# A change to a kernel

A Trainium2 kernel in raw Bass for eight cores. Each change is traced through the code before it is run; then its result is given, and at the end why.

## The inputs

From the reference program:

~~~python
D_MODEL = 1024
BATCH = 2
SEQ = 8192
DEPTH = 1
BLOCK = 128
N_META = 16
N_LEAD = BLOCK
FIRST_VALID = N_LEAD - N_META
HEAD_DIM = 64
BRANCH_WIDTH = D_MODEL // 2
N_BRANCH = 2
SB_HEADS = BRANCH_WIDTH // HEAD_DIM
SW_HEADS = BRANCH_WIDTH // HEAD_DIM
SW_KV_HEADS = 2
SW_GROUP = SW_HEADS // SW_KV_HEADS
SW_KV_WIDTH = SW_KV_HEADS * HEAD_DIM
WINDOW = 128
N_BUCKETS = 32
MAX_DISTANCE = 128
RMS_EPS = 1e-6
SPLIT_SIZES = (
    BRANCH_WIDTH, BRANCH_WIDTH, BRANCH_WIDTH, BRANCH_WIDTH,
    BRANCH_WIDTH, SW_KV_WIDTH, SW_KV_WIDTH, BRANCH_WIDTH,
    N_BRANCH * D_MODEL,
)
PROJ_WIDTH = sum(SPLIT_SIZES)
SPLIT_POINTS = tuple(int(i) for i in np.cumsum(SPLIT_SIZES)[:-1])
def setup_inputs(seed: int = 0) -> dict:
    key = jax.random.key(seed)
    ks = jax.random.split(key, 11)
    f32 = jnp.float32
    x = jax.random.normal(ks[0], (BATCH, SEQ, D_MODEL), f32)
    meta = jax.random.normal(ks[1], (N_META, D_MODEL), f32)
    rel_bias = 0.5 * jax.random.normal(ks[2], (N_BUCKETS, SW_HEADS), f32)
    norm_w = 1.0 + 0.05 * jax.random.normal(ks[3], (DEPTH, D_MODEL), f32)
    w_in = jax.random.normal(ks[4], (DEPTH, D_MODEL, PROJ_WIDTH), f32) * D_MODEL ** -0.5
    q_gain = 1.0 + 0.05 * jax.random.normal(ks[5], (DEPTH, HEAD_DIM), f32)
    k_gain = 1.0 + 0.05 * jax.random.normal(ks[6], (DEPTH, HEAD_DIM), f32)
    sinks = 0.5 * jax.random.normal(ks[7], (DEPTH, SW_HEADS), f32)
    w_branch = jax.random.normal(ks[8], (DEPTH, N_BRANCH, BRANCH_WIDTH, D_MODEL), f32) * BRANCH_WIDTH ** -0.5
    w_out = jax.random.normal(ks[9], (DEPTH, D_MODEL, D_MODEL), f32) * D_MODEL ** -0.5
    return {"x": x, "meta": meta, "rel_bias": rel_bias, "norm_w": norm_w, "w_in": w_in,
            "q_gain": q_gain, "k_gain": k_gain, "sinks": sinks, "w_branch": w_branch,
            "w_out": w_out}
~~~

## The kernel

This version passes the check below. Parts that the changes do not touch are left out, as marked.

~~~python
import contextlib
import numpy as np
import ml_dtypes
import concourse.bass as bass
import concourse.mybir as mybir
from concourse.bass_utils import run_bass_kernel_spmd
F32 = mybir.dt.float32
BF16 = mybir.dt.bfloat16
AF = mybir.ActivationFunctionType
ALU = mybir.AluOpType
D = 1024
SEQ = 8192
LP = SEQ + 128
NBLK = LP // 128
NOWN = 16
TOWN = NOWN * 128
EPS = 1e-6
NEG = -30000.0
# ... lines 19 to 21 left out
def kc_view(t, n):
    return t.rearrange("p (kc c) -> p kc c", kc=n)
def build_program():
    nc = bass.Bass("TRN2", target_bir_lowering=False)
    dt = nc.dram_tensor
    T = Ctx()
    T.hT = dt("hT", [D, LP], F32, kind="ExternalInput").ap()
    T.hTo = dt("hTo", [D, TOWN], F32, kind="ExternalInput").ap()
    T.hTs = dt("hTs", [D, TOWN], F32, kind="ExternalInput").ap()
    T.xo = dt("xo", [TOWN, D], F32, kind="ExternalInput").ap()
    T.w_in = dt("w_in", [D, 5376], F32, kind="ExternalInput").ap()
    T.w_br = dt("w_br", [1024, D], F32, kind="ExternalInput").ap()
    T.w_out = dt("w_out", [D, D], F32, kind="ExternalInput").ap()
    T.nw = dt("nw", [128, 8], F32, kind="ExternalInput").ap()
    T.gains = dt("gains", [128, 2], F32, kind="ExternalInput").ap()
    T.sinkP = dt("sinkP", [128, 4], F32, kind="ExternalInput").ap()
# ... lines 38 to 44 stand in the diff
    T.qt_d = dt("qt_d", [4, 128, TOWN], BF16, kind="Internal").ap()
    T.qh_d = dt("qh_d", [4, 128, TOWN], BF16, kind="Internal").ap()
    T.kh_d = dt("kh_d", [2, 128, 2 * TOWN], BF16, kind="Internal").ap()
    T.vb_d = dt("vb_d", [128, 32 * 128], BF16, kind="Internal").ap()
    T.zas_d = dt("zas_d", [4, 128, TOWN], BF16, kind="Internal").ap()
    T.zbs_d = dt("zbs_d", [4, 128, TOWN], BF16, kind="Internal").ap()
    T.g_d = dt("g_d", [16, 128, TOWN], BF16, kind="Internal").ap()
    T.oa_d = dt("oa_d", [4, 128, TOWN], BF16, kind="Internal").ap()
    T.ob_d = dt("ob_d", [4, 128, TOWN], BF16, kind="Internal").ap()
    with contextlib.ExitStack() as gst, nc.allow_low_precision(reason="bf16 matmul operands by design"):
        T.sem = lambda name: gst.enter_context(nc.semaphore(name))
        phase1(nc, T)
        phase_sb(nc, T)
        phase_swa(nc, T)
        phase4(nc, T)
    return nc
def mm_group(pe, out, pairs):
    n = len(pairs)
    ins = None
    for i, (l, r) in enumerate(pairs):
        ins = pe.matmul(out, lhsT=l, rhs=r, start=(i == 0), stop=(i == n - 1))
    return ins
def phase1(nc, T):
    with contextlib.ExitStack() as st:
        sb = lambda name, shape, dtype: st.enter_context(nc.sbuf_tensor(name, shape, dtype))
        pt = lambda name, shape, dtype: st.enter_context(nc.psum_tensor(name, shape, dtype))
        cb = sb("cb", [128, 1024], BF16)
# ... lines 72 to 79 left out
        R = sb("R", [128, 2, 512], F32)
# ... lines 81 to 101 left out
        ld_cb, ld_nw, ld_gt = T.sem("ld_cb"), T.sem("ld_nw"), T.sem("ld_gt")
        ld_xs = [T.sem("ld_xs%d" % i) for i in range(2)]
        ld_w = [T.sem("ld_w%d" % i) for i in range(2)]
        gq_rdy, eps_rdy = T.sem("gq_rdy"), T.sem("eps_rdy")
        sq_rdy, psr_rdy, rl_rdy, r_rdy, xw_rdy = (T.sem(n) for n in ("sq_rdy", "psr_rdy", "rl_rdy", "r_rdy", "xw_rdy"))
        w_rdy = T.sem("w_rdy")
        grp_rdy, ev_dve, ev_act = T.sem("grp_rdy"), T.sem("ev_dve"), T.sem("ev_act")
        sq2_rdy, psn_rdy, exl_rdy, ex_rdy, nrm_rdy = (T.sem(n) for n in ("sq2_rdy", "psn_rdy", "exl_rdy", "ex_rdy", "nrm_rdy"))
        st_k = [[T.sem("st_k%d%d" % (i, pp)) for pp in range(4)] for i in range(2)]
        st_v = [T.sem("st_v%d" % i) for i in range(2)]
        st_fo = [T.sem("st_fo%d" % i) for i in range(2)]
        st_vb = [T.sem("st_vb%d" % i) for i in range(2)]
# ... lines 114 to 176 left out
        def sync_prog(e):
            def load_x(c):
# ... lines 179 to 183 left out
                e.dma_start(out=prep_view(xs, c), in_=src.rearrange("(kc p) t -> p kc t", p=128)[:, :, t0:t0 + n]).then_inc(ld_xs[pbuf[c]], 16)
            def load_w(i):
                col0, n = wloads[i]
                if i >= 2:
                    e.wait_ge(w_rdy, i - 1)
                e.dma_start(out=kc_view(wst[:, i % 2, 0:8 * n], 8),
                            in_=T.w_in.rearrange("(kc p) c -> p kc c", p=128)[:, :, col0:col0 + n]).then_inc(ld_w[i % 2], 16)
            e.dma_start(out=cb[:], in_=T.cst[:, :]).then_inc(ld_cb, 16)
# ... lines 192 to 204 left out
            for b in range(2):
                e.wait_ge(st_k[b][0], 16 * ((9 if b == 0 else 8) + 8))
                for pp in range(1, 4):
                    e.wait_ge(st_k[b][pp], 16 * (9 if b == 0 else 8))
# ... lines 209 to 211 left out
        def pool_prog(e):
            for ci in range(17):
                src, t0, n = preps[ci]
                b = ci % 2
                for pp in range(4):
                    e.wait_ge(ev_dve, evno[grp[("K", ci, pp)]])
                    e.dma_start(out=T.kt_d[pp, :, t0:t0 + n], in_=kto[:, b, pp * 512:pp * 512 + n]).then_inc(st_k[b][pp], 16)
                nb, blk0 = n // 128, t0 // 128
# ... lines 220 to 229 left out
            for tile in range(2):
                for tq in range(4):
                    for g in range(2):
                        m = nrm[("KB", tile, tq, g)]
                        e.wait_ge(nrm_rdy, m + 1)
                        c0 = tile * TOWN + tq * 512
                        e.dma_start(out=T.kh_d[g, :, c0:c0 + 512], in_=kto[:, m % 2, 0:512]).then_inc(st_k[m % 2][0], 16)
                    vb_b = (tile * 4 + tq) % 2
                    s0 = (tile * 16 + tq * 4) * 128
# ... lines 239 to 306 left out
        def dve_prog(e):
            def norm_x(c):
# ... lines 309 to 313 left out
                if c < 17 and p is not None:
                    nbp = preps[p][2] // 128
                    e.wait_ge(grp_rdy, grp[("V", p, nbp - 1)] + 1)
# ... lines 317 to 320 left out
                ins = None
                for kc in range(8):
                    ins = e.scalar_tensor_tensor(out=xv[:, kc, :], in0=xsv[:, kc, :], scalar=nwt[:, kc:kc + 1], in1=R[:, pbuf[c], 0:n],
                                                 op0=ALU.mult, op1=ALU.mult)
                ins.then_inc(xw_rdy, 1)
            def cast_w(i, dsts):
                n = wloads[i][1]
                e.wait_ge(ld_w[i % 2], 16 * (i // 2 + 1))
                ins = None
                for d in dsts:
                    ins = e.tensor_copy(out=d, in_=kc_view(wst[:, i % 2, 0:8 * n], 8))
                ins.then_inc(w_rdy, 1)
# ... lines 333 to 354 left out
            for ci in range(17):
                n = preps[ci][2]
                for pp in range(4):
                    i = grp[("K", ci, pp)]
                    if ci >= 2:
                        e.wait_ge(st_k[ci % 2][pp], 16 * (ci // 2))
                    e.wait_ge(grp_rdy, i + 1)
                    e.tensor_copy(out=kto[:, ci % 2, pp * 512:pp * 512 + n], in_=ps[:, i % 2, 0:n]).then_inc(ev_dve, 1)
# ... lines 363 to 391 left out
            for tile in range(2):
                for tq in range(4):
                    if tile == 0 and tq + 1 < 4:
                        norm_x(22 + tq)
                    for g in range(2):
# ... lines 397 to 399 left out
                        m0 = m - nrm[("KB", 0, 0, 0)]
                        e.wait_ge(st_k[m % 2][0], 16 * ((9 if m % 2 == 0 else 8) + m0 // 2))
                        if m0 == 0:
                            for b in range(2):
                                for pp in range(1, 4):
                                    e.wait_ge(st_k[b][pp], 16 * (9 if b == 0 else 8))
# ... lines 406 to 413 left out
        def act_prog(e):
            def rms_x(c):
# ... lines 416 to 425 left out
                e.activation(out=Rl[:, 0:n], in_=psr[:, 0:n], func=AF.Ln, bias=epsb[:, 0:1], scale=1.0 / D).then_inc(rl_rdy, 1)
# ... lines 427 to 429 left out
                e.activation(out=R[:, b, 0:n], in_=Rl[:, 0:n], func=AF.Exp, scale=-0.5).then_inc(r_rdy, 1)
            def head_rstd(key):
# ... lines 432 to 442 left out
                e.activation(out=ex[:, b, :], in_=ex[:, b, :], func=AF.Exp, scale=-0.5).then_inc(ex_rdy, 1)
# ... lines 444 to 456 left out
            for fi in range(NF):
                for tq in range(4):
# ... lines 459 to 462 left out
                    elif feats[fi][0] in ("silu", "sig"):
# ... lines 464 to 466 left out
                        e.activation(out=fo[:, fi % 2, tq * 512:(tq + 1) * 512], in_=ps[:, i % 2, :],
                                     func=AF.Sigmoid if feats[fi][0] == "sig" else AF.Silu).then_inc(ev_act, 1)
            rms_x(21)
            for tile in range(2):
                for tq in range(4):
                    if tile == 0 and tq + 1 < 4:
                        rms_x(22 + tq)
                    for g in range(2):
                        head_rstd(("KB", tile, tq, g))
        with nc.Block() as block:
            block.sync(sync_prog)
            block.gpsimd(pool_prog)
            block.tensor(pe_prog)
            block.vector(dve_prog)
            block.scalar(act_prog)
# ... lines 482 to 734 stand in the diff
            block.tensor(pe_prog)
            block.vector(dve_prog)
            block.scalar(act_prog)
def phase_swa(nc, T):
    with contextlib.ExitStack() as st:
        sb = lambda name, shape, dtype: st.enter_context(nc.sbuf_tensor(name, shape, dtype))
        pt = lambda name, shape, dtype: st.enter_context(nc.psum_tensor(name, shape, dtype))
        cb = sb("w_cb", [128, 1024], BF16)
        QH = sb("w_QH", [128, 8, TOWN], BF16)
        KH = sb("w_KH", [128, 2, 2 * TOWN], BF16)
        VB = sb("w_VB", [128, 32 * 128], BF16)
        BM = sb("w_BM", [128, 2, 2048], F32)
        swt = sb("w_swt", [128, 512], F32)
        sk = sb("w_sk", [128, 4], F32)
        esk = sb("w_esk", [128, 4], F32)
# ... lines 750 to 752 left out
        ObT = sb("w_ObT", [128, 4, TOWN], BF16)
        lg = pt("w_lg", [128, 2, 1024], F32)
        OD = pt("w_OD", [128, 2, 512], F32)
        ones64 = cb[:, 384:448]
        units = [(k, g) for k in range(NOWN) for g in range(2)]
        NU = len(units)
        ld_c3, qhz_rdy, ld_qh, ld_kh, ld_vb, ld_sw, ld_sk = (T.sem("w_" + n) for n in ("ld_c3", "qhz_rdy", "ld_qh", "ld_kh", "ld_vb", "ld_sw", "ld_sk"))
        ld_bm = [T.sem("w_ld_bm%d" % i) for i in range(2)]
        esk_rdy, bm_rdy, lg_rdy, lgs_rdy, p_rdy, od_rdy, den_rdy, dnl_rdy, dnr_rdy, ob_rdy, st_ob = (T.sem("w_" + n) for n in (
            "esk_rdy", "bm_rdy", "lg_rdy", "lgs_rdy", "p_rdy", "od_rdy", "den_rdy", "dnl_rdy", "dnr_rdy", "ob_rdy", "st_ob"))
        def sync_prog(e):
            e.dma_start(out=cb[:], in_=T.cst[:, :]).then_inc(ld_c3, 16)
            e.wait_ge(qhz_rdy, 1)
            for pq in range(4):
                for rh in range(2):
                    e.dma_start(out=QH[rh * 64:(rh + 1) * 64, pq * 2 + rh, :], in_=T.qh_d[pq, rh * 64:(rh + 1) * 64, :]).then_inc(ld_qh, 16)
# ... lines 769 to 776 left out
            for pq in range(4):
                e.dma_start(out=T.ob_d[pq], in_=ObT[:, pq, :]).then_inc(st_ob, 16)
            e.wait_ge(st_ob, 16 * 4)
        def pe_prog(e):
            def logits(ui):
# ... lines 782 to 785 left out
                ins = None
                for hl in range(4):
                    h = 4 * g + hl
                    for tile in range(2):
                        ins = e.matmul(lg[:, lb, (hl * 2 + tile) * 128:(hl * 2 + tile + 1) * 128],
                                       lhsT=KH[:, g, tile * TOWN + k * 128:tile * TOWN + (k + 1) * 128],
                                       rhs=QH[:, h, k * 128:(k + 1) * 128], start=True, stop=True)
                ins.then_inc(lg_rdy, 1)
            def values(ui):
                k, g = units[ui]
                lb = ui % 2
                e.wait_ge(p_rdy, ui + 1)
                if ui >= 2:
                    e.wait_ge(ob_rdy, ui - 1)
                ins = None
                for hl in range(4):
                    pql, rh = hl // 2, hl % 2
                    for tile in range(2):
                        slot = tile * 16 + k
                        rhs = P[:, lb, (hl * 2 + tile) * 128:(hl * 2 + tile + 1) * 128]
                        e.matmul(OD[rh * 64:(rh + 1) * 64, lb, pql * 128:(pql + 1) * 128],
                                 lhsT=VB[:, slot * 128 + g * 64:slot * 128 + (g + 1) * 64], rhs=rhs,
                                 start=(tile == 0 and pql == 0), stop=True, tile_position=(0, rh * 64), skip_group_check=True)
                        ins = e.matmul(OD[rh * 64:(rh + 1) * 64, lb, 256 + pql * 128:256 + (pql + 1) * 128], lhsT=ones64, rhs=rhs,
                                       start=False, stop=True, tile_position=(0, rh * 64), skip_group_check=True)
                ins.then_inc(od_rdy, 1)
# ... lines 812 to 821 left out
        def dve_prog(e):
            def add_bias(ui):
# ... lines 824 to 828 left out
                e.tensor_tensor(out=lgs[:, lb, :], in0=lg[:, lb, :], in1=BM[:, 1 if k == 0 else 0, g * 1024:(g + 1) * 1024], op=ALU.add).then_inc(lgs_rdy, 1)
            e.memset(QH[:], 0.0).then_inc(qhz_rdy, 1)
            e.wait_ge(ld_sw, 16)
            for var in range(2):
                e.wait_ge(ld_bm[var], 16)
                ins = None
                for h in range(8):
                    ins = e.tensor_tensor(out=BM[:, var, h * 256:(h + 1) * 256], in0=BM[:, var, h * 256:(h + 1) * 256],
                                          in1=swt[:, var * 256:(var + 1) * 256], op=ALU.add)
                ins.then_inc(bm_rdy, 1)
# ... lines 839 to 841 left out
            for ui in range(NU):
# ... lines 843 to 849 left out
                ins = None
                for pql in range(2):
                    ins = e.tensor_scalar(out=dn[:, lb, pql * 128:(pql + 1) * 128], in0=OD[:, lb, 256 + pql * 128:256 + (pql + 1) * 128],
                                          scalar1=esk[:, 2 * g + pql:2 * g + pql + 1], scalar2=None, op0=ALU.add)
                ins.then_inc(den_rdy, 1)
                e.wait_ge(dnr_rdy, ui + 1)
                for pql in range(2):
                    ins = e.tensor_tensor(out=ObT[:, 2 * g + pql, k * 128:(k + 1) * 128], in0=OD[:, lb, pql * 128:(pql + 1) * 128],
                                          in1=dn[:, lb, pql * 128:(pql + 1) * 128], op=ALU.mult)
                ins.then_inc(ob_rdy, 1)
        def act_prog(e):
            def expo(ui):
# ... lines 862 to 865 left out
                e.activation(out=P[:, lb, :], in_=lgs[:, lb, :], func=AF.Exp).then_inc(p_rdy, 1)
            e.wait_ge(ld_sk, 16)
            e.activation(out=esk[:], in_=sk[:], func=AF.Exp).then_inc(esk_rdy, 1)
            expo(0)
            for ui in range(NU):
# ... lines 871 to 876 left out
                e.activation(out=dn[:, lb, :], in_=dn[:, lb, :], func=AF.Exp, scale=-1.0).then_inc(dnr_rdy, 1)
# ... lines 878 to 882 left out
def phase4(nc, T):
    with contextlib.ExitStack() as st:
        sb = lambda name, shape, dtype: st.enter_context(nc.sbuf_tensor(name, shape, dtype))
        pt = lambda name, shape, dtype: st.enter_context(nc.psum_tensor(name, shape, dtype))
# ... lines 887 to 897 left out
        py = pt("f_py", [128, 4, 512], F32)
# ... lines 899 to 901 left out
        ld_w4 = [T.sem("f_ld_w%d" % i) for i in range(2)]
        w4_rdy, br_rdy, y_rdy, m1_rdy, m2_rdy, mg_rdy, o_rdy, ot_rdy = (T.sem("f_" + n) for n in (
            "w4_rdy", "br_rdy", "y_rdy", "m1_rdy", "m2_rdy", "mg_rdy", "o_rdy", "ot_rdy"))
        ld_oz = [T.sem("f_ld_oz%d" % i) for i in range(2)]
        ld_gg = [T.sem("f_ld_gg%d" % i) for i in range(2)]
        ld_xt = [T.sem("f_ld_xt%d" % i) for i in range(2)]
        st_out = [T.sem("f_st_out%d" % i) for i in range(2)]
# ... lines 909 to 933 left out
        def pool_prog(e):
            for tq in range(4):
# ... lines 936 to 941 left out
                for dc in range(8):
# ... lines 943 to 946 left out
                    e.tensor_tensor(out=mgv[:, dc, :], in0=m1[:, dc % 2, :], in1=m2[:, dc % 2, :], op=ALU.add).then_inc(mg_rdy, 1)
        def pe_prog(e):
            e.wait_ge(w4_rdy, 4)
            for tq in range(4):
                brv, mgv = view(br, tq, 8), view(mg, tq, 8)
                e.wait_ge(br_rdy, tq + 1)
                for dc in range(8):
                    n = 8 * tq + dc
                    for brn in range(2):
                        if n >= 2:
                            e.wait_ge(m1_rdy if brn == 0 else m2_rdy, n - 1)
                        mm_group(e, py[:, (dc % 2) * 2 + brn, :],
                                 [(Wbv[:, brn * 4 + cc, dc * 128:(dc + 1) * 128], brv[:, brn * 4 + cc, :]) for cc in range(4)]).then_inc(y_rdy, 1)
# ... lines 960 to 968 left out
        def dve_prog(e):
# ... lines 970 to 973 left out
            for tq in range(4):
# ... lines 975 to 987 left out
                for tb in range(4):
                    for eh in range(2):
                        n = 8 * tq + tb * 2 + eh
                        e.wait_ge(o_rdy, n + 1)
                        e.tensor_tensor(out=xtv[:, tb, eh * 512:(eh + 1) * 512], in0=po[:, n % 2, :], in1=xtv[:, tb, eh * 512:(eh + 1) * 512], op=ALU.add).then_inc(ot_rdy, 1)
# ... lines 993 to 1010 left out
def host_prep(x, meta, rel_bias, norm_w, w_in, q_gain, k_gain, sinks, w_branch, w_out):
    f32 = np.float32
    x = np.asarray(x, f32)
    B = x.shape[0]
    hTs_b = []
# ... lines 1016 to 1027 left out
    for pq in range(4):
        sinkP[0:64, pq] = sk[2 * pq]
        sinkP[64:128, pq] = sk[2 * pq + 1]
    s_i = np.arange(128)[:, None]
    t_i = np.arange(128)[None, :]
    rel0 = 128 + t_i - s_i
    rel1 = t_i - s_i
    rb = np.asarray(rel_bias, f32)
    biasG = np.zeros((128, 8, 2, 128), f32)
    for h in range(8):
        biasG[:, h, 0, :] = rb[_t5_buckets(rel0), h]
        biasG[:, h, 1, :] = rb[_t5_buckets(rel1), h]
    vis0 = (rel0 < 128)
    vis1 = (rel1 >= 0)
    swm_gen = np.stack([np.where(vis0, 0.0, NEG), np.where(vis1, 0.0, NEG)], axis=1).astype(f32)
    cst = np.zeros((128, 1024), f32)
    jj = np.arange(128)[:, None]
    ss = np.arange(128)[None, :]
    cst[:, 0:128] = np.eye(128)
    cst[:, 128:256] = np.where(jj >= ss, -1.0, 0.0)
    cst[:, 256:384] = np.where(jj < ss, -1.0, 0.0)
    cst[:, 384:512] = 1.0
    cst[:, 512:576] = 1.0
    cst[:, 640 + 64:768] = 1.0
# ... lines 1052 to 1082 stand in the diff
    nc = build_program()
    res = run_bass_kernel_spmd(nc, in_maps, core_ids=list(range(8)))
    B = 2
    outp = np.zeros((B, SEQ, D), np.float32)
    for c in range(8):
        b, j = c // 4, c % 4
        o = np.asarray(res.results[c]["out"], np.float32)
        for k in range(NOWN):
            n = 4 * k + 1 + j
            outp[b, (n - 1) * 128:n * 128] = o[k * 128:(k + 1) * 128]
    return outp
~~~

## The check

Each version is built for the chip and then run in the instruction-level simulator with its race detector on. The run must end, and the outputs must be finite and agree with the reference within bounds. A version can fail by a data race, a semaphore race, a deadlock, NaN or inf, wrong values, a read of memory that it has not written, or a refusal by the build. The simulator fills memory that was never written with NaN and refuses most reads of bytes that still belong to an earlier tile.

## Change 1, to the kernel above

~~~diff
--- before.py
+++ after.py
@@ -38,7 +38,7 @@
     T.biasG = dt("biasG", [128, 2048], F32, kind="ExternalInput").ap()
     T.swm = dt("swm", [128, 512], F32, kind="ExternalInput").ap()
     T.cst = dt("cst", [128, 1024], BF16, kind="ExternalInput").ap()
-    T.sbm = dt("sbm", [128, 9 * 1024], BF16, kind="ExternalInput").ap()
+    T.cst2 = dt("cst2", [128, 512], BF16, kind="ExternalInput").ap()
     T.out = dt("out", [TOWN, D], F32, kind="ExternalOutput").ap()
     T.kt_d = dt("kt_d", [4, 128, LP], BF16, kind="Internal").ap()
     T.v_d = dt("v_d", [128, NBLK * 512], BF16, kind="Internal").ap()
@@ -482,253 +482,303 @@
 def phase_sb(nc, T):
     with contextlib.ExitStack() as st:
         sb = lambda name, shape, dtype: st.enter_context(nc.sbuf_tensor(name, shape, dtype))
-        pt = lambda name, shape, dtype: st.enter_context(nc.psum_tensor(name, shape, dtype))
-        NB = 4
-        NR = 5
-        NZ = 4
+        NBMAX = 25
+        RS = 26
+        NK = 8
+        NV = 3
         cb = sb("b_cb", [128, 1024], BF16)
-        mb = sb("b_mb", [128, 9 * 1024], BF16)
-        KTr = sb("b_KTr", [128, NR, 2 * NB * 128], BF16)
-        Vr = sb("b_Vr", [128, NR, NB * 256], BF16)
-        QT = sb("b_QT", [128, 8, TOWN], BF16)
-        zs = sb("b_zs", [128, NZ, NB * 1024], F32)
-        Lp = sb("b_Lp", [128, 3, NB * 1024], BF16)
-        W = sb("b_W", [128, 3, NB * 1024], BF16)
-        oo = sb("b_oo", [128, 2, 512], BF16)
-        zA = pt("b_zA", [128, 2, 1024], F32)
-        B = pt("b_B", [128, 1024], F32)
-        O2 = pt("b_O", [128, 2, 512], F32)
+        cs2 = sb("b_cs2", [128, 512], BF16)
+        QT = sb("b_QT", [128, 4, TOWN], BF16)
+        KT = sb("b_KT", [128, NK, 4 * 512], BF16)
+        V = sb("b_V", [128, NV, 4 * 512], BF16)
+        LW = sb("b_LW", [128, RS, 2048], BF16)
+        CS = sb("b_CS", [128, NBMAX, 512], BF16)
+        base = sb("b_base", [128, 512], F32)
+        Oacc = sb("b_Oacc", [128, 1024], F32)
+        oo = sb("b_oo", [128, 2, 1024], BF16)
+        warm = sb("b_warm", [128, 2], F32)
+        Z = st.enter_context(nc.psum_tensor("b_Z", [128, 8 * 512], F32))
         ident = cb[:, 0:128]
         negTri = cb[:, 128:256]
-        negRest = cb[:, 256:384]
-        ld_c2, ld_mb, qz_rdy, ld_q = T.sem("ld_c2"), T.sem("ld_mb"), T.sem("qz_rdy"), T.sem("ld_q")
-        ld_k = [T.sem("ld_k%d" % i) for i in range(NR)]
-        ld_v = [T.sem("ld_v%d" % i) for i in range(NR)]
-        z_rdy, zs_rdy, lp_rdy, tri_rdy, rest_rdy, arg_rdy, w_rdy, av_rdy, oo_rdy = (T.sem("b_" + n) for n in (
-            "z_rdy", "zs_rdy", "lp_rdy", "tri_rdy", "rest_rdy", "arg_rdy", "w_rdy", "av_rdy", "oo_rdy"))
-        st_oa = [[T.sem("st_oa%d%d" % (i, c)) for c in range(2)] for i in range(2)]
+        ind = cs2[:, 0:32]
+        negOnes = cs2[:, 128:256]
+        diag2 = cs2[:, 256:512]
+        O = Z[:, 4 * 512:6 * 512]
+        C = Z[:, 6 * 512:7 * 512]
+        ld_c2, ld_q = T.sem("ld_c2"), T.sem("ld_q")
+        ld_k = [T.sem("ld_k%d" % i) for i in range(NK)]
+        ld_v = [T.sem("ld_v%d" % i) for i in range(NV)]
+        za_rdy, lp_rdy, fold_rdy, cs_rdy, base_rdy, arg_rdy, w_rdy, av_rdy, oacc_rdy, oo_rdy = (T.sem("b_" + n) for n in (
+            "za_rdy", "lp_rdy", "fold_rdy", "cs_rdy", "base_rdy", "arg_rdy", "w_rdy", "av_rdy", "oacc_rdy", "oo_rdy"))
+        st_oa = [T.sem("st_oa%d" % i) for i in range(2)]
         steps = []
-        for hf in range(2):
-            for ip in range(8):
-                for kb in range(8 * ip + 8, -1, -1):
-                    act = [1] if kb > 8 * ip + 4 else [0, 1]
-                    kr = kb - (8 * ip + 1)
-                    mt = kr if kr >= 0 else (8 if kb == 0 else None)
-                    first = {c: (kb == (8 * ip + 8 if c == 1 else 8 * ip + 4)) for c in act}
-                    steps.append(dict(hf=hf, ip=ip, kb=kb, act=act, mt=mt, first=first, last=(kb == 0)))
         batches = []
-        for si, stp in enumerate(steps):
-            f0 = steps[batches[-1][0]] if batches else None
-            if batches and len(batches[-1]) < NB and f0["hf"] == stp["hf"] and f0["ip"] == stp["ip"] and f0["act"] == stp["act"]:
-                batches[-1].append(si)
-            else:
-                batches.append([si])
+        for ip in range(8):
+            n = 8 * ip + 9
+            parts = -(-n // NBMAX)
+            sizes = [n // parts + (1 if i < n % parts else 0) for i in range(parts)]
+            kb = n - 1
+            for pi, sz in enumerate(sizes):
+                bt = dict(ip=ip, s0=len(steps), n=sz, first=(pi == 0), last=(pi == parts - 1))
+                for i in range(sz):
+                    steps.append(dict(ip=ip, kb=kb, b=len(batches), i=i, half=(kb > 8 * ip + 4),
+                                      diag=(1 if kb == 8 * ip + 8 else 0 if kb == 8 * ip + 4 else None)))
+                    kb -= 1
+                batches.append(bt)
         nbt = len(batches)
-        place = {}
-        for bi, bt in enumerate(batches):
-            for j, si in enumerate(bt):
-                place[si] = (bi, j)
-        pair = {}
-        for si, stp in enumerate(steps):
-            for c in stp["act"]:
-                pair[(si, c)] = len(pair) + 1
-        pairs_of_batch = [pair[(bt[-1], steps[bt[-1]]["act"][-1])] for bt in batches]
-        unit = [stp["hf"] * 8 + stp["ip"] for stp in steps]
-        def bview(t, slot, bi):
-            bt = batches[bi]
-            lo, hi = (512, 1024) if steps[bt[0]]["act"] == [1] else (0, 1024)
-            return t[:, slot, :].rearrange("p (j c) -> p j c", c=1024)[:, 0:len(bt), lo:hi]
-        def kblock(si):
-            bi, j = place[si]
-            return steps[si]["kb"] - steps[batches[bi][-1]]["kb"]
+        chunks = []
+        for b, bt in enumerate(batches):
+            for i0 in range(0, bt["n"], 4):
+                m = min(4, bt["n"] - i0)
+                s0 = bt["s0"] + i0
+                for s in range(s0, s0 + m):
+                    steps[s]["chunk"] = len(chunks)
+                    steps[s]["j"] = steps[s]["kb"] - steps[s0 + m - 1]["kb"]
+                chunks.append(dict(b=b, s0=s0, m=m, lo=steps[s0 + m - 1]["kb"], end=s0 + m))
+        chunks_of = [[c for c in range(len(chunks)) if chunks[c]["b"] == b] for b in range(nbt)]
+        cs_no, base_no = {}, {}
+        for s, stp in enumerate(steps):
+            if not (stp["i"] == 0 and batches[stp["b"]]["first"]):
+                cs_no[s] = len(cs_no) + 1
+        for b, bt in enumerate(batches):
+            if not bt["last"]:
+                base_no[b] = len(base_no) + 1
+        fold_no = {}
+        for s, stp in enumerate(steps):
+            if stp["kb"] > 0:
+                fold_no[s] = len(fold_no) + 1
+        oacc_no = {}
+        for b, bt in enumerate(batches):
+            if not bt["last"]:
+                oacc_no[b] = len(oacc_no) + 1
+        def cols(t, nb, half):
+            if half:
+                return t.rearrange("p (m c t) -> p m c t", c=2, t=128)[:, :, 1, :]
+            return t
+        def first_pass_bank(x):
+            return Z[:, x * 1024:(x + 1) * 1024]
+        def second_pass_banks(s):
+            h = steps[s]["i"] % 2
+            return Z[:, h * 2048:(h + 1) * 2048]
         vsrc = T.v_d.rearrange("p (blk c) -> p blk c", c=512)
         def sync_prog(e):
-            def load_kv(bi):
-                bt = batches[bi]
-                hf = steps[bt[0]]["hf"]
-                kb_lo, kb_hi = steps[bt[-1]]["kb"], steps[bt[0]]["kb"]
-                nj = kb_hi - kb_lo + 1
-                slot = bi % NR
-                if bi >= NR:
-                    e.wait_ge(av_rdy, batches[bi - NR][-1] + 1)
-                e.dma_start(out=KTr[:, slot, :].rearrange("p (g t) -> p g t", g=2)[:, :, 0:nj * 128],
-                            in_=T.kt_d[2 * hf:2 * hf + 2, :, kb_lo * 128:(kb_hi + 1) * 128].rearrange("g p t -> p g t")).then_inc(ld_k[slot], 16)
-                e.dma_start(out=Vr[:, slot, 0:nj * 256].rearrange("p (j c) -> p j c", c=256),
-                            in_=vsrc[:, kb_lo:kb_hi + 1, hf * 256:(hf + 1) * 256]).then_inc(ld_v[slot], 16)
+            def load_k(c):
+                ch, slot = chunks[c], c % NK
+                if c >= NK:
+                    e.wait_ge(arg_rdy, chunks[c - NK]["end"])
+                e.dma_start(out=KT[:, slot, :].rearrange("p (g t) -> p g t", g=4)[:, :, 0:ch["m"] * 128],
+                            in_=T.kt_d[:, :, ch["lo"] * 128:(ch["lo"] + ch["m"]) * 128].rearrange("g p t -> p g t")).then_inc(ld_k[slot], 16)
+            def load_v(c):
+                ch, slot = chunks[c], c % NV
+                if c >= NV:
+                    e.wait_ge(av_rdy, chunks[c - NV]["end"])
+                e.dma_start(out=V[:, slot, 0:ch["m"] * 512].rearrange("p (j c) -> p j c", c=512),
+                            in_=vsrc[:, ch["lo"]:ch["lo"] + ch["m"], :]).then_inc(ld_v[slot], 16)
             e.dma_start(out=cb[:], in_=T.cst[:, :]).then_inc(ld_c2, 16)
-            for mt in range(3):
-                e.dma_start(out=mb[:, mt * 3072:(mt + 1) * 3072], in_=T.sbm[:, mt * 3072:(mt + 1) * 3072]).then_inc(ld_mb, 16)
-            e.wait_ge(qz_rdy, 1)
+            e.dma_start(out=cs2[:], in_=T.cst2[:, :]).then_inc(ld_c2, 16)
             for g in range(4):
-                for rh in range(2):
-                    e.dma_start(out=QT[rh * 64:(rh + 1) * 64, g * 2 + rh, :], in_=T.qt_d[g, rh * 64:(rh + 1) * 64, :]).then_inc(ld_q, 16)
-            for bi in range(nbt):
-                load_kv(bi)
+                e.dma_start(out=QT[:, g, :], in_=T.qt_d[g, :, :]).then_inc(ld_q, 16)
+            for b in range(nbt + 1):
+                kc = chunks_of[b] if b < nbt else []
+                vc = chunks_of[b - 1] if b >= 1 else []
+                for i in range(max(len(kc), len(vc))):
+                    if i < len(kc):
+                        load_k(kc[i])
+                    if i < len(vc):
+                        load_v(vc[i])
             for ob in range(2):
-                for c in range(2):
-                    e.wait_ge(st_oa[ob][c], 16 * 8)
+                e.wait_ge(st_oa[ob], 16 * 4)
         def pool_prog(e):
-            for hf in range(2):
-                for ip in range(8):
-                    un = hf * 8 + ip
-                    e.wait_ge(oo_rdy, un + 1)
-                    for c in range(2):
-                        k = 2 * ip + c
-                        e.dma_start(out=T.oa_d[2 * hf:2 * hf + 2, :, k * 128:(k + 1) * 128].rearrange("g p t -> p g t"),
-                                    in_=oo[:, un % 2, c * 256:(c + 1) * 256].rearrange("p (g t) -> p g t", g=2)).then_inc(st_oa[un % 2][c], 16)
+            for ip in range(8):
+                e.wait_ge(oo_rdy, ip + 1)
+                e.dma_start(out=T.oa_d[:, :, 2 * ip * 128:(2 * ip + 2) * 128].rearrange("g p t -> p g t"),
+                            in_=oo[:, ip % 2, :].rearrange("p (g t) -> p g t", g=4)).then_inc(st_oa[ip % 2], 16)
         def pe_prog(e):
-            def scores(si):
-                stp = steps[si]
-                zb = si % 2
-                bi, j = place[si]
-                slot, jb = bi % NR, kblock(si)
-                if j == 0:
-                    e.wait_ge(ld_k[slot], 16 * (bi // NR + 1))
-                if si >= 2:
-                    e.wait_ge(zs_rdy, si - 1)
+            def scores(s, z, x):
+                stp = steps[s]
+                slot, j = stp["chunk"] % NK, stp["j"]
+                q0 = 2 * stp["ip"] * 128
                 ins = None
-                for c in stp["act"]:
-                    k = 2 * stp["ip"] + c
-                    for hl in range(4):
-                        pp, rh = hl // 2, hl % 2
-                        qi = (stp["hf"] * 2 + pp) * 2 + rh
-                        ins = e.matmul(zA[:, zb, c * 512 + hl * 128:c * 512 + (hl + 1) * 128],
-                                       lhsT=KTr[:, slot, pp * NB * 128 + jb * 128:pp * NB * 128 + (jb + 1) * 128],
-                                       rhs=QT[:, qi, k * 128:(k + 1) * 128], start=(hl == 0), stop=True, skip_group_check=True)
-                    if stp["mt"] is not None:
-                        m0 = stp["mt"] * 1024 + c * 512
-                        ins = e.matmul(zA[:, zb, c * 512:(c + 1) * 512], lhsT=ident, rhs=mb[:, m0:m0 + 512],
-                                       start=False, stop=True, skip_group_check=True)
-                ins.then_inc(z_rdy, 1)
-            def tri(si, c):
-                bi, j = place[si]
-                if j == 0:
-                    e.wait_ge(lp_rdy, bi + 1)
-                if pair[(si, c)] >= 3 and steps[si]["first"][c]:
-                    e.wait_ge(arg_rdy, pair[(si, c)] - 1)
-                e.matmul(B[:, c * 512:(c + 1) * 512], lhsT=negTri, rhs=Lp[:, bi % 3, j * 1024 + c * 512:j * 1024 + (c + 1) * 512],
-                         start=steps[si]["first"][c], stop=True, skip_group_check=True).then_inc(tri_rdy, 1)
-            def rest(si, c):
-                bi, j = place[si]
-                e.wait_ge(arg_rdy, pair[(si, c)])
-                e.matmul(B[:, c * 512:(c + 1) * 512], lhsT=negRest, rhs=Lp[:, bi % 3, j * 1024 + c * 512:j * 1024 + (c + 1) * 512],
-                         start=False, stop=True, skip_group_check=True).then_inc(rest_rdy, 1)
-            def values(bi):
-                slot = bi % NR
-                e.wait_ge(w_rdy, bi + 1)
-                e.wait_ge(ld_v[slot], 16 * (bi // NR + 1))
-                for si in batches[bi]:
-                    stp = steps[si]
-                    j, jb = place[si][1], kblock(si)
-                    ob = stp["ip"] % 2
-                    if stp["kb"] == 8 * stp["ip"] + 8 and unit[si] >= 2:
-                        e.wait_ge(oo_rdy, unit[si] - 1)
-                    ins = None
-                    for c in stp["act"]:
-                        for hl in range(4):
-                            pp, rh = hl // 2, hl % 2
-                            ins = e.matmul(O2[rh * 64:(rh + 1) * 64, ob, c * 256 + pp * 128:c * 256 + (pp + 1) * 128],
-                                           lhsT=Vr[:, slot, jb * 256 + hl * 64:jb * 256 + (hl + 1) * 64],
-                                           rhs=W[:, bi % 3, j * 1024 + c * 512 + hl * 128:j * 1024 + c * 512 + (hl + 1) * 128],
-                                           start=(c == 1 and stp["first"][1] and pp == 0), stop=True,
-                                           tile_position=(0, rh * 64), skip_group_check=True)
-                    ins.then_inc(av_rdy, 1)
-            e.wait_ge(ld_c2, 16)
-            e.wait_ge(ld_mb, 48)
-            e.wait_ge(ld_q, 16 * 8)
-            for bi in range(2):
-                for si in batches[bi]:
-                    scores(si)
-            done = 0
-            for bi in range(nbt):
-                bt = batches[bi]
-                nxt = list(batches[bi + 2]) if bi + 2 < nbt else []
-                for idx, si in enumerate(bt):
-                    acts = steps[si]["act"]
-                    if idx == 0:
-                        for c in acts:
-                            tri(si, c)
-                    if nxt:
-                        scores(nxt.pop(0))
-                    for c in acts:
-                        rest(si, c)
-                        if idx + 1 < len(bt):
-                            tri(bt[idx + 1], c)
-                for sj in nxt:
-                    scores(sj)
-                if bi % 2 == 0 and bi >= 2:
-                    values(bi - 2)
-                    values(bi - 1)
-                    done = bi
-            for bi in range(done, nbt):
-                values(bi)
+                for pq in range(2):
+                    pp = 2 * x + pq
+                    for rh in range(2):
+                        c0 = (2 * x + rh) * 512 + pq * 256
+                        lo = 128 if stp["half"] else 0
+                        ins = e.matmul(z[:, c0 + lo:c0 + 256], lhsT=KT[rh * 64:(rh + 1) * 64, slot, pp * 512 + j * 128:pp * 512 + (j + 1) * 128],
+                                       rhs=QT[rh * 64:(rh + 1) * 64, pp, q0 + lo:q0 + 256], start=(pq == 0), stop=True, skip_group_check=True)
+                if stp["diag"] is not None:
+                    for rh in range(2):
+                        c0 = (2 * x + rh) * 512
+                        ins = e.matmul(z[:, c0:c0 + 512].rearrange("p (m c t) -> p m c t", c=2, t=128)[:, :, stp["diag"], :], lhsT=ident,
+                                       rhs=diag2.rearrange("p (m t) -> p m t", t=128), start=False, stop=True, skip_group_check=True)
+                return ins
+            def first_pass(s, x):
+                stp = steps[s]
+                if x == 0 and s == chunks[stp["chunk"]]["s0"]:
+                    e.wait_ge(ld_k[stp["chunk"] % NK], 16 * (stp["chunk"] // NK + 1))
+                if stp["i"] == 0:
+                    if x == 0 and s > 0:
+                        e.wait_ge(w_rdy, s)
+                else:
+                    e.wait_ge(lp_rdy, 2 * (s - 1) + x + 1)
+                scores(s, Z[:, 0:2048], x).then_inc(za_rdy, 1)
+            def fold(s):
+                stp = steps[s]
+                e.wait_ge(lp_rdy, 2 * s + 2)
+                if s in cs_no and stp["i"] > 0:
+                    e.wait_ge(cs_rdy, cs_no[s])
+                ins = None
+                for g in range(4):
+                    ins = e.matmul(cols(C[32 * g:32 * g + 32, :], 1, stp["half"]), lhsT=ind,
+                                   rhs=cols(LW[:, s % RS, g * 512:(g + 1) * 512], 1, stp["half"]),
+                                   start=(stp["i"] == 0), stop=True, tile_position=(0, 32 * g), skip_group_check=True)
+                ins.then_inc(fold_rdy, 1)
+            def tri(s, x):
+                stp = steps[s]
+                z = second_pass_banks(s)
+                for g in (2 * x, 2 * x + 1):
+                    ins = e.matmul(cols(z[:, g * 512:(g + 1) * 512], 1, stp["half"]), lhsT=negTri,
+                                   rhs=cols(LW[:, s % RS, g * 512:(g + 1) * 512], 1, stp["half"]), start=False, stop=True, skip_group_check=True)
+                return ins
+            def carry(s):
+                stp = steps[s]
+                z = second_pass_banks(s)
+                part = stp["half"] or (stp["diag"] == 0)
+                e.wait_ge(cs_rdy, cs_no[s])
+                for g in range(4):
+                    ins = e.matmul(cols(z[:, g * 512:(g + 1) * 512], 1, part), lhsT=negOnes[32 * g:32 * g + 32, :],
+                                   rhs=cols(CS[32 * g:32 * g + 32, stp["i"], :], 1, part), start=False, stop=True,
+                                   tile_position=(32 * g, 0), skip_group_check=True)
+                return ins
+            def values(s):
+                stp = steps[s]
+                bt = batches[stp["b"]]
+                slot, j = stp["chunk"] % NV, stp["j"]
+                if stp["i"] == 0:
+                    e.wait_ge(w_rdy, bt["s0"] + bt["n"])
+                if s == chunks[stp["chunk"]]["s0"]:
+                    e.wait_ge(ld_v[slot], 16 * (stp["chunk"] // NV + 1))
+                lo = 128 if stp["half"] else 0
+                for pp in range(4):
+                    for rh in range(2):
+                        c0 = (pp // 2) * 512 + (pp % 2) * 256
+                        w0 = (2 * (pp // 2) + rh) * 512 + (pp % 2) * 256
+                        h = 2 * pp + rh
+                        ins = e.matmul(O[rh * 64:(rh + 1) * 64, c0 + lo:c0 + 256], lhsT=V[:, slot, j * 512 + h * 64:j * 512 + (h + 1) * 64],
+                                       rhs=LW[:, s % RS, w0 + lo:w0 + 256], start=(stp["i"] == 0 and pp % 2 == 0), stop=True,
+                                       tile_position=(0, rh * 64), skip_group_check=True)
+                ins.then_inc(av_rdy, 1)
+            e.wait_ge(ld_c2, 32)
+            e.wait_ge(ld_q, 16 * 4)
+            for b, bt in enumerate(batches):
+                s0, n = bt["s0"], bt["n"]
+                prev = batches[b - 1] if b else None
+                av = 0
+                for i in range(n):
+                    s = s0 + i
+                    first_pass(s, 0)
+                    upto = (prev["n"] * (2 * i + 1)) // (2 * n) if prev else 0
+                    while av < upto:
+                        values(prev["s0"] + av)
+                        av += 1
+                    first_pass(s, 1)
+                    if i > 0:
+                        fold(s - 1)
+                    upto = (prev["n"] * (i + 1)) // n if prev else 0
+                    while av < upto:
+                        values(prev["s0"] + av)
+                        av += 1
+                last = s0 + n - 1
+                for i in range(n):
+                    s = s0 + i
+                    z = second_pass_banks(s)
+                    if i == 0:
+                        e.wait_ge(lp_rdy, 2 * last + 1)
+                    elif i == 1:
+                        if bt["last"]:
+                            e.wait_ge(cs_rdy, cs_no[last])
+                        else:
+                            e.wait_ge(base_rdy, base_no[b])
+                        if b and prev["last"]:
+                            e.wait_ge(oo_rdy, prev["ip"] + 1)
+                        elif b:
+                            e.wait_ge(oacc_rdy, oacc_no[b - 1])
+                    else:
+                        e.wait_ge(w_rdy, s - 1)
+                    scores(s, z, 0)
+                    tri(s, 0)
+                    if i == 0 and last in fold_no:
+                        fold(last)
+                    scores(s, z, 1)
+                    ins = tri(s, 1)
+                    if s in cs_no:
+                        ins = carry(s)
+                    ins.then_inc(arg_rdy, 1)
+            for s in range(batches[-1]["s0"], len(steps)):
+                values(s)
         def dve_prog(e):
-            def copy_z(si):
-                bi, j = place[si]
-                lo = 512 if steps[si]["act"] == [1] else 0
-                if bi >= NZ and j == 0:
-                    e.wait_ge(w_rdy, bi - NZ + 1)
-                e.wait_ge(z_rdy, si + 1)
-                e.tensor_copy(out=zs[:, bi % NZ, j * 1024 + lo:(j + 1) * 1024], in_=zA[:, si % 2, lo:1024]).then_inc(zs_rdy, 1)
-            def add_z(si, c):
-                bi, j = place[si]
-                zv = zs[:, bi % NZ, j * 1024 + c * 512:j * 1024 + (c + 1) * 512]
-                e.wait_ge(zs_rdy, si + 1)
-                e.wait_ge(tri_rdy, pair[(si, c)])
-                e.tensor_tensor(out=zv, in0=B[:, c * 512:(c + 1) * 512], in1=zv, op=ALU.add).then_inc(arg_rdy, 1)
-            def out_of(bi):
-                for si in batches[bi]:
-                    if steps[si]["last"]:
-                        un = unit[si]
-                        e.wait_ge(av_rdy, si + 1)
-                        if un >= 2:
-                            for c in range(2):
-                                e.wait_ge(st_oa[un % 2][c], 16 * (un // 2))
-                        e.tensor_copy(out=oo[:, un % 2, :], in_=O2[:, un % 2, :]).then_inc(oo_rdy, 1)
-            e.memset(QT[:], 0.0).then_inc(qz_rdy, 1)
-            for bi in range(2):
-                for si in batches[bi]:
-                    copy_z(si)
-            done = 0
-            for bi in range(nbt):
-                nxt = list(batches[bi + 2]) if bi + 2 < nbt else []
-                for si in batches[bi]:
-                    for c in steps[si]["act"]:
-                        add_z(si, c)
-                    if nxt:
-                        copy_z(nxt.pop(0))
-                for sj in nxt:
-                    copy_z(sj)
-                if bi % 2 == 0 and bi >= 2:
-                    out_of(bi - 2)
-                    out_of(bi - 1)
-                    done = bi
-            for bi in range(done, nbt):
-                out_of(bi)
+            def sums(b):
+                bt = batches[b]
+                s0, n = bt["s0"], bt["n"]
+                if not bt["first"]:
+                    e.wait_ge(arg_rdy, s0)
+                    e.wait_ge(base_rdy, base_no[b - 1])
+                    e.tensor_copy(out=CS[:, 0, :], in_=base[:]).then_inc(cs_rdy, 1)
+                elif b:
+                    e.wait_ge(arg_rdy, s0)
+                for i in range(1, n):
+                    s = s0 + i
+                    part = steps[s]["half"] or steps[s]["diag"] == 0
+                    e.wait_ge(fold_rdy, fold_no[s - 1])
+                    if bt["first"]:
+                        ins = e.tensor_copy(out=cols(CS[:, i, :], 1, part), in_=cols(C, 1, part))
+                    else:
+                        ins = e.tensor_tensor(out=CS[:, i, :], in0=C, in1=base[:], op=ALU.add)
+                    ins.then_inc(cs_rdy, 1)
+                if b:
+                    outputs(b - 1)
+                if not bt["last"]:
+                    e.wait_ge(fold_rdy, fold_no[s0 + n - 1])
+                    if bt["first"]:
+                        e.tensor_copy(out=base[:], in_=C).then_inc(base_rdy, 1)
+                    else:
+                        e.tensor_tensor(out=base[:], in0=C, in1=base[:], op=ALU.add).then_inc(base_rdy, 1)
+            def outputs(b):
+                bt = batches[b]
+                ip = bt["ip"]
+                e.wait_ge(av_rdy, bt["s0"] + bt["n"])
+                if bt["last"] and ip >= 2:
+                    e.wait_ge(st_oa[ip % 2], 16 * (ip // 2))
+                if not bt["first"]:
+                    e.wait_ge(oacc_rdy, oacc_no[b - 1])
+                if bt["first"] and bt["last"]:
+                    e.tensor_copy(out=oo[:, ip % 2, :], in_=O).then_inc(oo_rdy, 1)
+                elif bt["last"]:
+                    e.tensor_tensor(out=oo[:, ip % 2, :], in0=O, in1=Oacc[:], op=ALU.add).then_inc(oo_rdy, 1)
+                elif bt["first"]:
+                    e.tensor_copy(out=Oacc[:], in_=O).then_inc(oacc_rdy, 1)
+                else:
+                    e.tensor_tensor(out=Oacc[:], in0=O, in1=Oacc[:], op=ALU.add).then_inc(oacc_rdy, 1)
+            for b in range(nbt):
+                sums(b)
+            outputs(nbt - 1)
         def act_prog(e):
-            def softplus(bi):
-                e.wait_ge(zs_rdy, batches[bi][-1] + 1)
-                if bi >= 3:
-                    e.wait_ge(rest_rdy, pairs_of_batch[bi - 3])
-                e.activation(out=bview(Lp, bi % 3, bi), in_=bview(zs, bi % NZ, bi), func=AF.Softplus).then_inc(lp_rdy, 1)
-            def weight(bi):
-                e.wait_ge(arg_rdy, pairs_of_batch[bi])
-                if bi >= 3:
-                    e.wait_ge(av_rdy, batches[bi - 3][-1] + 1)
-                e.activation(out=bview(W, bi % 3, bi), in_=bview(zs, bi % NZ, bi), func=AF.Exp).then_inc(w_rdy, 1)
-            softplus(0)
-            lp_next, w_next = 1, 0
-            for bi in range(nbt):
-                if bi % 2 == 0:
-                    while lp_next < nbt and lp_next <= bi + 2:
-                        softplus(lp_next)
-                        lp_next += 1
-                else:
-                    while w_next <= bi:
-                        weight(w_next)
-                        w_next += 1
-            for bi in range(w_next, nbt):
-                weight(bi)
+            e.wait_ge(ld_c2, 32)
+            for b, bt in enumerate(batches):
+                e.activation(out=warm[:, 0:1], in_=cs2[:, 0:1], func=AF.Softplus)
+                for s in range(bt["s0"], bt["s0"] + bt["n"]):
+                    if s >= RS:
+                        e.wait_ge(av_rdy, s - RS + 1)
+                    for x in range(2):
+                        e.wait_ge(za_rdy, 2 * s + x + 1)
+                        half = steps[s]["half"]
+                        e.activation(out=cols(LW[:, s % RS, x * 1024:(x + 1) * 1024], 2, half), in_=cols(first_pass_bank(x), 2, half),
+                                     func=AF.Softplus).then_inc(lp_rdy, 1)
+                e.activation(out=warm[:, 1:2], in_=cs2[:, 0:1], func=AF.Exp)
+                for s in range(bt["s0"], bt["s0"] + bt["n"]):
+                    half = steps[s]["half"]
+                    e.wait_ge(arg_rdy, s + 1)
+                    e.activation(out=cols(LW[:, s % RS, :], 4, half), in_=cols(second_pass_banks(s), 4, half), func=AF.Exp).then_inc(w_rdy, 1)
         with nc.Block() as block:
             block.sync(sync_prog)
             block.gpsimd(pool_prog)
@@ -1052,31 +1102,29 @@
     cst[0:64, 768:832] = 1.0
     cst[64:128, 832:896] = 1.0
     cst_bf = cst.astype(ml_dtypes.bfloat16)
+    cst2 = np.zeros((128, 512), f32)
+    cst2[np.arange(128), np.arange(128) // 4] = 1.0
+    cst2[:, 128:256] = -1.0
+    cst2[:, 256:384] = np.where(s_i < t_i, 0.0, NEG)
+    cst2[:, 384:512] = cst2[:, 256:384]
+    cst2_bf = cst2.astype(ml_dtypes.bfloat16)
     in_maps = []
     for c in range(8):
         b, j = c // 4, c % 4
         own = [4 * k + 1 + j for k in range(NOWN)]
-        hT = hTs_b[b]
-        hTo = np.ascontiguousarray(np.concatenate([hT[:, n * 128:(n + 1) * 128] for n in own], axis=1))
-        hTs = np.ascontiguousarray(np.concatenate([hT[:, (n - 1) * 128:n * 128] for n in own], axis=1))
+        hT = np.zeros((D, LP), f32)
+        hT[:, (3 - j) * 128:] = hTs_b[b][:, 0:LP - (3 - j) * 128]
+        hTo = np.ascontiguousarray(np.concatenate([hT[:, (4 * k + 4) * 128:(4 * k + 5) * 128] for k in range(NOWN)], axis=1))
+        hTs = np.ascontiguousarray(np.concatenate([hT[:, (4 * k + 3) * 128:(4 * k + 4) * 128] for k in range(NOWN)], axis=1))
         xo = np.ascontiguousarray(np.concatenate([x[b, (n - 1) * 128:n * 128] for n in own], axis=0))
         swm = np.zeros((128, 2, 2, 128), f32)
         swm[:, 0] = swm_gen
         swm[:, 1] = swm_gen
         if own[0] == 1:
             swm[0:112, 1, 0, :] = NEG
-        sbm = np.zeros((128, 9, 2, 4, 128), f32)
-        for kr in range(8):
-            for cc in range(2):
-                d = kr - 4 * cc - j
-                if d > 0:
-                    sbm[:, kr, cc] = NEG
-                elif d == 0:
-                    sbm[:, kr, cc] = np.where(s_i < t_i, 0.0, NEG)[:, None, :]
-        sbm[0:112, 8] = NEG
         in_maps.append(dict(hT=hT, hTo=hTo, hTs=hTs, xo=xo, w_in=w_in0, w_br=w_br0, w_out=w_out0, nw=nw, gains=gains,
                             sinkP=sinkP, biasG=biasG.reshape(128, 2048), swm=swm.reshape(128, 512), cst=cst_bf,
-                            sbm=sbm.reshape(128, 9 * 1024).astype(ml_dtypes.bfloat16)))
+                            cst2=cst2_bf))
     return in_maps
 def kernel(x, meta, rel_bias, norm_w, w_in, q_gain, k_gain, sinks, w_branch, w_out):
     in_maps = host_prep(x, meta, rel_bias, norm_w, w_in, q_gain, k_gain, sinks, w_branch, w_out)
~~~

### Trace

1. The diff, hunk by hunk.
   - Dram inputs: `sbm` goes, `cst2` [128,512] BF16 comes.
   - `phase_sb`: new SBUF tiles `cs2`, `KT`, `V`, `LW`, `CS`, `base`, `Oacc`, `warm`; one PSUM tensor `Z` of eight banks; new semaphores (`za_rdy`, `lp_rdy`, `fold_rdy`, `cs_rdy`, `base_rdy`, `arg_rdy`, `w_rdy`, `av_rdy`, `oacc_rdy`, `oo_rdy`).
   - Each batch now has two passes: scores and softplus, then scores again plus corrections and exp.
   - `host_prep`: `cst2` is built, and `hT` is shifted right by `(3 - j) * 128`.

2. Space, in bytes per partition: cb 2048, cs2 1024, QT 16384, KT 32768, V 12288, LW 106496, CS 25600, base 2048, Oacc 4096, oo 4096, warm 8. The sum is 206856. About 208 KiB is usable, so about 6,000 bytes remain. `Z` is 8*512*4 = 16 KiB, exactly all of PSUM.

3. Host shift. An own block n = 4k+1+j moves to 4k+4. The diagonal of k=2ip is then 8ip+4 and that of k=2ip+1 is 8ip+8, matching `diag` and `half`. For k=15 the block is 64, the last of 65. The front holds zero columns, hence zero K and zero V rows. They come last in the descending order, so their weights multiply zeros and feed no other key. Whether `hTs_b` is zero in its first 112 columns is set in lines left out.

4. Arithmetic. `negTri` yields minus the sum over j >= s. `ind` folds partition p into row p//4, and `negOnes` sums the 32 rows with sign -1. `CS[i]` holds the folds through i-1, plus `base` in a later part. The argument z - own suffix - carry is the old one.

5. Operands. Scores contract 64 rows at partition 0 or 64, and rh selects bank `2x + rh`, so the two row tiles never share a bank. The carry uses row tile 32g into bank g, again one bank per row tile. Full-height `tri` and `ident` matmuls occupy every row group. Scores give no `tile_position`; the Trainium skill ties the tile to the operands' start partitions, and whether the builder infers it is not printed.

6. Written bits. In a score bank, `pq == 0` has start, and `pq == 1` meets cleared bits and overwrites. In `values`, even pp starts banks 4 and 5 per 64-partition half, and odd pp overwrites. The c=0 columns, skipped by half steps, find clear bits at their first full step. Every first batch has at least 9 steps, of which 4 are half, so all columns are written before `outputs`.

7. First-pass banks. x=0 uses banks 0-1 and x=1 banks 2-3. For i > 0, `first_pass` waits `lp_rdy >= 2*(s-1)+x+1`: step 1 x=0 waits 1, x=1 waits 2. Each count is exactly the softplus that last read those banks. For i=0 of a later batch, `w_rdy >= s` covers all earlier exps on both bank halves.

8. Second pass, i=0. It writes banks 0-3, both x halves. The question is whether both softplus reads of step `last` are finished. The lines are `e.wait_ge(lp_rdy, 2 * last + 1)`, then `scores(s, z, 0)`, `tri(s, 0)`, `if i == 0 and last in fold_no: fold(last)`, and `scores(s, z, 1)`. ACT increments once per (s, x): x=0 of `last` makes 2*last+1, and x=1 makes 2*last+2. The wait therefore frees banks 0-1 only.
   - Non-final part: `last` has kb > 0 and is in `fold_no`. `fold(last)` begins with `lp_rdy >= 2*last+2`, which stands before `scores(s, z, 1)`. Banks 2-3 are free.
   - Final part: `last` has kb = 0, and `if stp["kb"] > 0` keeps it out of `fold_no`. No fold runs.

9. Batch 0 by hand: ip=0, n=9, first and last, steps 0..8 with kb 8..0, last=8. ACT's final softplus of the pass is s=8, x=1. It reads `Z[:, 1024:2048]` in full (half is false) and takes `lp_rdy` from 17 to 18. Before the second pass PE has waited `lp_rdy >= 16` in `fold(7)`, then waits 17. At s=0 it runs `scores(0, z, 0)` and `tri(0, 0)` with no wait, skips the fold, and issues `scores(0, z, 1)`. That writes columns 1152:1280 and 1408:1536 of bank 2 and the matching ones of bank 3, with a start flag.

10. Does another wait order it? Inside `scores` and `tri` there is none. Step 0 is not in `cs_no`, and a carry would come later anyway. In batch 0 no `values` run. For i=0 no `cs_rdy` or `base_rdy` wait is taken, and the last CS copy depends on `fold(7)`, which needs only 16. PE cannot learn from `za_rdy`, its own increment. So an ACT read and a PE write of banks 2-3 have nothing between them. PE's queue order says nothing about ACT. The Trainium skill's PSUM page names TensorE writing a bank × quadrant while ScalarE reads it as a collision. The same gap recurs in the final part of each of the eight ip values.

11. The remaining places, briefly.
    - i=1 writes banks 4-7: `cs_rdy`/`base_rdy` frees C, and `oo_rdy` or `oacc_rdy` frees O.
    - i >= 2 waits `w_rdy >= s-1`, the exp of step s-2 on the same half.
    - For i > 0, `fold(s)` waits `cs_no[s]` before writing C.
    - In-place exp on LW waits `arg_rdy`, which follows `tri` and the fold on PE.

12. Progress. For n=24 after n=25, softplus of index i needs i values of the earlier batch, and (25*i)//24 have been issued by the end of trip i-1. For n=25 after 17, index 24 needs 16, and (17*24)//25 = 16. K slots hold 8 chunks against at most 7 per batch. No cycle appears, so the run reaches the second pass of batch 0.

13. Weighing. The deciding fault is the wait of 17 where banks 2-3 need 18, with the fold that carries the missing wait absent in every final part. It is a missing order on every schedule and is met first in batch 0. The unprinted inference of the scores' row tile is a lesser risk. The forecast is a data race on PSUM banks 2-3 between ACT's last softplus and PE's first second-pass scores.

Verdict before the run: it fails with a data race (chance of passing: 4 in 100).

### Result

The version failed with a data race.

~~~text
PsumBankConflict: PSUM bank conflict (core 0): PE WRITE(b_Z) and the earlier Activation READ(b_Z) both use PSUM bank 2, partitions 0-31, and nothing orders them: the earlier instruction is Activation instruction #351 and engine PE is only synchronized with Activation instructions through #350.
Prior Instruction I-19368 : ACT Activation out=[dt.bfloat16@b_LW_set+17408:[[53248, 128], [1, 1024]]] in=[dt.float32@b_Z_set+1024:[[4096, 128], [1, 1024]], 0, 1, 0] func=ActivationFunctionType.Softplus  update:S[b_lp_rdy]++1
Current Instruction I-6203 :  PE Matmult out=[dt.float32@b_Z_set+1152:[[4096, 128], [1, 128]]] in=[dt.bfloat16@b_QT_set+4224:[[8192, 64], [1, 128]], dt.bfloat16@b_KT_set+1408:[[16384, 64], [1, 128]]] start_tensor_calc=True stop_tensor_calc=True tile_size=(64, 128) tile_position=(0, 0) 
~~~

## Trying a fix

Steps 8 to 10 found this. `b_LW_set+17408` is slot 8 plus 1024, step 8's x=1 softplus; `b_Z_set+1152`, with `b_QT_set+4224` and `b_KT_set+1408`, is `scores(0, z, 1)`. Bank 2 needs `lp_rdy` 18, which final parts never await; the skipped fold's branch should supply it.

~~~diff
--- before.py
+++ after.py
@@ -710,4 +710,6 @@
                     if i == 0 and last in fold_no:
                         fold(last)
+                    elif i == 0:
+                        e.wait_ge(lp_rdy, 2 * last + 2)
                     scores(s, z, 1)
                     ins = tri(s, 1)
~~~

Every part now waits for `2 * last + 2` before `scores(s, z, 1)`, through the fold or through the new branch. The awaited softplus needs only `za_rdy` from the first pass and `av_rdy` from values already issued, so no cycle arises. Space and counts stay. The other bank, slot and column hand-overs recount correctly; what remains is a fault in numerics or in the left-out lines that the race hid. Chance of passing: 88 in 100.

The patched version passed the check.

The pass confirms that the missing `lp_rdy` wait was the fault and that the race hid no second one in this check; the patched version was not run on a chip. The new branch cures it without surplus order: it acts only where the fold is skipped, and `scores(s, z, 0)` and `tri(s, 0)` may still overlap the last softplus. All of the change is kept. The same slip shows at no other printed hand-over of banks.

## Why change 1 failed

The rule, stated by the message and by the Trainium skill's PSUM page: PE may not write a PSUM bank and quadrant that ACT may still be reading. In `phase_sb` before the change, the score data that ACT read was only `zs` in SBUF; DVE's `copy_z` emptied `zA`, and `scores` waited on `zs_rdy` before reusing a slot.

A chip could be harmed too (not run): an overlap raises `PSUM_COLLISION` and mostly gives the reader wrong data, and PE could overwrite scores not yet read.

The trace in hindsight. The forecast was right. Steps 8 to 10 decided it and hold, and the message's instruction pair is the one that step 9 wrote down.

Step 1 has a slip that does not touch the verdict: it lists `lp_rdy`, `arg_rdy`, `w_rdy`, `av_rdy` and `oo_rdy` among the new semaphores, but the removed lines of `phase_sb` already declared those five names.

Step 5 says too much with "again one bank per row tile". In bank 1 the scores use rows 64 to 127 and the carry rows 32 to 63; in bank 2 they use rows 0 to 63 and 64 to 95. The full-height `tri` stands between them in PE's queue. The same step left the scores' row tile open; the printed `tile_size=(64, 128) tile_position=(0, 0)` settles that it is inferred for the low rows, and the patched version, which scores the same way, built and ran.

Step 3 rested on left-out lines for `hTs_b`. Step 12 tested two batch pairs only; the passing run supports the rest.

To carry over. When a buffer-free wait sits inside a helper that is called under a condition, list the cases where the helper is skipped, here the final part with kb = 0, and recount the semaphore for every bank the next write touches.
